# A change to a kernel

A Trainium2 kernel in raw Bass. Each change is traced through the code before it is run; then its result is given, and at the end why.

## The inputs

From the reference program:

~~~python
D_MODEL = 1024
BATCH = 1
SEQ = 512
DEPTH = 2
RET_HEADS = 4
RET_DK = 128
RET_DV = 128
RET_CHUNK = 128
ROPE_BASE = 10000.0
GDN_HEADS = 4
GDN_DK = 128
GDN_DV = 128
GDN_CHUNK = 64
SHORT_CONV = 4
RET_WIDTH = RET_HEADS * RET_DV
GDN_WIDTH = GDN_HEADS * GDN_DV
MIX0_OUT = RET_WIDTH + GDN_WIDTH
MIX0_SPLITS = (RET_HEADS * RET_DK, RET_HEADS * RET_DK, RET_WIDTH, RET_WIDTH,
               GDN_HEADS * GDN_DK, GDN_HEADS * GDN_DK, GDN_WIDTH, GDN_WIDTH,
               GDN_HEADS, GDN_HEADS)
MIX0_IN = sum(MIX0_SPLITS)
D_RNN = D_MODEL
LRU_BLOCKS = 8
LRU_BLOCK = D_RNN // LRU_BLOCKS
LRU_CONV = 4
LRU_C = 8.0
D_FF = ((8 * D_MODEL // 3 + 127) // 128) * 128
FFN_CONV = 3
EPS = 1e-6
N_EVEN = (DEPTH + 1) // 2
N_ODD = DEPTH // 2
HEAD_DIM = 64
SB_HEADS = 8
SWA_HEADS = 8
SWA_KV_HEADS = 2
WINDOW = 128
BLOCK = 128
D_FF_2 = 4 * D_MODEL
ROPE_THETA = 10000.0
NORM_EPS = 1e-6
N_BRANCHES = 2
SB_WIDTH = SB_HEADS * HEAD_DIM
SWA_Q_WIDTH = SWA_HEADS * HEAD_DIM
def setup_inputs(seed=0):
    out = dict(first_inputs(seed))
    for name, value in second_inputs(seed + 1).items():
        if name != "x":
            out[name + "_2"] = value
    return out
def setup_inputs(seed=0):
    import zlib
    import numpy as np
    out = dict(_drawn_inputs(seed))
    spreads = {}
    factors = {'gdn_out_gain': 4.845,
     'lru_b_a': 8.0,
     'lru_b_x': 8.0,
     'ffn_conv_b': 4.536,
     'mix_norm_g_2': 4.674,
     'q_norm_g_2': 8.0,
     'k_norm_g_2': 8.0,
     'sinks_2': 8.0}
    for name, (base, spread) in spreads.items():
        noise = np.random.default_rng([zlib.crc32(name.encode()), seed]).standard_normal(out[name].shape)
        drawn = base * np.exp(spread * noise) if base else spread * noise
        out[name] = __import__('jax').numpy.asarray(drawn.astype(out[name].dtype))
    for name, factor in factors.items():
        out[name] = (out[name] * factor).astype(out[name].dtype)
    return out
~~~

## The kernel

This version passes the check below. Parts that the changes do not touch are left out, as marked.

~~~python
import numpy as np
import concourse.bass as bass
import concourse.mybir as mybir
F32 = mybir.dt.float32
F32R = mybir.dt.float32r
BF16 = mybir.dt.bfloat16
ALU = mybir.AluOpType
ACT = mybir.ActivationFunctionType
AX = mybir.AxisListType
P = 128
T = 512
D = 1024
KT = D // P
TC = T // P
HEADS = 4
DK = 128
FF_TILES = 22
LRU_TILES = 8
LAYERS2 = 2
MLP_GROUPS = 4
EPS = 1e-6
NEG = -1e30
LEVELS = 7
# ... lines 24 to 30 stand in the diff
KEY_AT = [0, T, 2 * T - P, 3 * T - 3 * P]
KEYS = 4 * T - 6 * P
def vector_layout():
    cols, at = {}, 0
    for name, n in (("norm_mix", 2 * KT), ("norm_ffn", 2 * KT), ("norm_final", KT),
                    ("gdn_conv", 4 * 12), ("gdn_gain", 1), ("a_log", HEADS), ("dt_bias", HEADS),
# ... lines 37 to 44 left out
CONST_W = (("ident", P), ("ones", P), ("halves", P), ("tri_le", P), ("neg_tri", P), ("neg_ones", P),
           ("levels", LEVELS * P), ("sb_mask", P), ("swa_mask", 3 * P), ("cos128", T), ("sin128", T),
           ("cos64", T), ("sin64", T), ("ret_decay", HEADS * T))
CON, NCON = {}, 0
for _n, _w in CONST_W:
    CON[_n] = (NCON, _w)
# ... lines 51 to 57 stand in the diff
        for first, n in FF_GROUPS:
            out += [("up", layer, i, j) for i in range(first, first + n) for j in range(2)]
            out += [("down", layer, first, m) for m in range(KT)]
        return out
    units += ffn(0)
    units += [("lru_x", m) for m in range(LRU_TILES)]
# ... lines 64 to 67 left out
    for layer in range(LAYERS2):
# ... lines 69 to 72 left out
        for g in range(MLP_GROUPS):
            units += [("mlp_up", layer, g, i) for i in range(KT)]
            units += [("mlp_down", layer, g, m) for m in range(KT)]
    return units
ORDER = unit_order()
UNIT = {name: n for n, name in enumerate(ORDER)}
# ... lines 79 to 84 stand in the diff
BANK = {name: unit_bank(name) for name in ORDER}
class Done:
    def __init__(self, sem, plan):
        self.sem, self.plan, self.n = sem, plan, 0
    def mark(self, *event):
        self.n += 1
        self.plan[event] = self.n
        return self.sem, 1
    def at(self, *event):
        return self.sem, self.plan.get(event, 1)
    def now(self):
        return self.sem, self.n
class Numbered:
    def __init__(self, sem):
        self.sem = sem
    def mark(self):
        return self.sem, 1
    def at(self, u):
        return self.sem, u + 1
class Arena:
    def __init__(self, nc, name, base):
        self.nc, self.name, self.at = nc, name, base
    def take(self, name, shape, dt=F32):
        size = int(np.prod(shape[1:])) * (2 if dt == BF16 else 4)
        t = self.nc.alloc_sbuf_tensor_at(f"{name}_{self.name}", shape, dt, offset=self.at)
# ... lines 110 to 118 stand in the diff
        self.unit_done = Numbered(nc.alloc_semaphore("unit_done"))
        self.hi_done = Numbered(nc.alloc_semaphore("hi_done"))
# ... lines 121 to 126 stand in the diff
        self.att_loaded = nc.alloc_semaphore("att_loaded")
        self.out_stored = nc.alloc_semaphore("out_stored")
        self.next_hi = self.next_lo = 0
        arena = Arena(nc, "k", nc.sbuf_base + -nc.sbuf_base % 32)
        sbuf = arena.take
        self.raw = sbuf("raw", [P, RAW, UW])
        self.w_hi = sbuf("w_hi", [P, SPLIT, UW], F32R)
        self.w_lo = sbuf("w_lo", [P, SPLIT, UW], F32R)
        self.h = sbuf("h", [P, KT, T])
        self.x_hi = sbuf("x_hi", [P, KT, T], F32R)
        self.x_lo = sbuf("x_lo", [P, KT, T], F32R)
        gates_at = arena.at
        self.y_hi = sbuf("y_hi", [P, KT, T], F32R)
        self.y_lo = sbuf("y_lo", [P, KT, T], F32R)
        self.ssum = sbuf("ssum", [P, T])
        self.vec = sbuf("vec", [P, NVEC])
        self.con = sbuf("con", [P, NSMALL])
        self.sq2 = sbuf("sq", [P, 2, T])
        self.sq = self.sq2[:, 0, :]
# ... lines 146 to 152 stand in the diff
        self.ident, self.ones, self.halves = (self.con[:, CON[n][0]:CON[n][0] + P] for n in ("ident", "ones", "halves"))
    def vcol(self, name, i=0, n=1):
        at = VEC[name] + i
        return self.vec[:, at:at + n]
    def const(self, name):
        at, w = CON[name]
        return self.w_con[:, at:at + w]
def mixer_memory(k):
    take = Arena(k.nc, "mix", k.base).take
    k.cos128, k.sin128, k.decay = take("cos", [P, T]), take("sin", [P, T]), take("decay", [P, T])
    k.tri_le, k.levels = take("tri_le", [P, P]), take("levels", [P, LEVELS, P])
    k.col = {n: take(n, [P, HEADS, TC]) for n in ("beta", "g", "gc", "egl", "tail", "kscale")}
    k.t8 = [take(f"t8{i}", [P, TC, HEADS]) for i in range(3)]
    k.neg_a = take("neg_a", [P, HEADS])
# ... lines 167 to 173 stand in the diff
    k.dec, k.decb, k.expg = [take(n, [P, T]) for n in ("dec", "decb", "expg")]
    k.um, k.xs, k.inv, k.invT = [take(n, [P, T]) for n in ("um", "xs", "inv", "invT")]
    k.kb, k.kt = [take(n, [P, T]) for n in ("kb", "kt")]
    k.state, k.vnew = take("state", [P, P]), take("vnew", [P, P])
    k.mix_lands = [k.mpad[1][:, 3:], k.mpad[0][:, 3:], k.mpad[2][:, 3:], k.gate_d[:]]
# ... lines 179 to 182 left out
    take = Arena(k.nc, "lru", k.base).take
# ... lines 184 to 189 left out
    take = arena.take
# ... lines 191 to 196 left out
    arena.at = shared
# ... lines 198 to 206 left out
    arena.at = shared
    k.g_t = take("g_t", [P, 2, 2, T])
    k.m_hi, k.m_lo = take("m_hi", [P, KT, T], F32R), take("m_lo", [P, KT, T], F32R)
    arena.at = shared
# ... lines 211 to 216 left out
class Fill:
    def __init__(self, units, piece):
        self.units, self.piece, self.at = list(units), piece, 0
    def part(self, n=1):
        for _ in range(n):
            if self.at < PARTS * len(self.units):
                n_unit, at = divmod(self.at, PARTS)
                self.piece(n_unit, self.units[n_unit], at)
                self.at += 1
    def rest(self):
        self.part(PARTS * len(self.units) - self.at)
# ... lines 228 to 230 left out
    for _, j in order:
# ... lines 232 to 239 left out
    for _ in range(parts - 1):
# ... lines 241 to 247 left out
    b, at = [(2, 0), (3, 0), (4, 0), (3, T - P)][j]
# ... lines 249 to 253 left out
def ch(x, c):
    return x[:, c * P:c * P + P]
def by_tile(x):
    return x[:].rearrange("p (c i) -> p c i", c=TC)
def pe_program(k):
    pe, bank = k.nc.tensor, k.bank
    act_done, dve_done, unit_done, lo_done = k.act_done, k.dve_done, k.unit_done, k.lo_done
    mark = k.pe_done.mark
    emptied = {}
# ... lines 263 to 268 left out
    def blocks(u, b, ks, xh, xl, K, made=None):
        if ks[0] == 0:
            pe.wait_ge(*lo_done.at(u))
            if b in emptied:
                by, event = emptied[b]
                pe.wait_ge(*by.at(*event))
        for kk in ks:
            if made:
                pe.wait_ge(*dve_done.at(*made(kk)))
            mm = product(bank[b][:], u % SPLIT, kk, xh[:, kk, :], xl[:, kk, :], kk == 0, kk == K - 1)
        if ks[-1] == K - 1:
            mm.then_inc(*unit_done.mark())
    def project(name, xh, xl, event, K=KT):
        u = UNIT[name]
        blocks(u, BANK[name], range(K), xh, xl, K)
        emptied[BANK[name]] = (dve_done, (event, u))
    def wave(names, xh, xl, event, made, K=KT, between=None):
        for n, name in enumerate(names[:AHEAD]):
            blocks(UNIT[name], BANK[name], range(K - 1), xh, xl, K, made if n == 0 else None)
        if between:
            between()
        for n, name in enumerate(names[:AHEAD]):
            blocks(UNIT[name], BANK[name], [K - 1], xh, xl, K, made if n == 0 else None)
            emptied[BANK[name]] = (dve_done, (event, UNIT[name]))
        for name in names[AHEAD:]:
            project(name, xh, xl, event, K)
    def sum_squares(dst, src, stage):
        pe.wait_ge(*dve_done.at("ssum", stage, KT - 1))
# ... lines 297 to 328 stand in the diff
        v_r, q_r, k_r = k.land_r[2], k.land_r[0], k.land_r[1]
        pe.wait_ge(*dve_done.at("g_rows", hd))
        pe.matmul(bank[5][:], k.ones, rows[:], start=True, stop=True).then_inc(*mark("g_cols", hd))
        fill.part(3)
        pe.wait_ge(*dve_done.at("beta_rows", hd))
        pe.matmul(bank[6][:], k.ones, rows[:], start=True, stop=True).then_inc(*mark("beta_cols", hd))
        pe.wait_ge(*act_done.at("k_sq", hd))
        pe.matmul(bank[3][:], k.ones, k.mrot[:], start=True, stop=True).then_inc(*mark("k_sum", hd))
        pe.wait_ge(*act_done.at("q_sq", hd))
        pe.matmul(bank[7][:], k.ones, k.sq, start=True, stop=True).then_inc(*mark("q_sum", hd))
        pe.wait_ge(*dve_done.at("fill", UNIT["mix", hd, 4]))
        for c in range(TC):
            mm = pe.transpose(ch(bank[2], c), ch(v_r, c), k.ident)
        mm.then_inc(*mark("vr_t", hd))
        fill.part(3)
        fill.part(2)
        pe.wait_ge(*dve_done.at("k_unit", hd))
        for c in range(TC):
            pe.matmul(ch(bank[4], c), ch(k.mk, c), ch(k.mk, c), start=True, stop=True)
            mm = pe.transpose(ch(bank[3], c), ch(k.mk, c), k.ident)
        mm.then_inc(*mark("kk", hd))
        pe.wait_ge(*dve_done.at("q_unit", hd))
        for c in range(TC):
            mm = pe.matmul(ch(bank[5], c), ch(k.mk, c), ch(k.mq, c), start=True, stop=True)
        mm.then_inc(*mark("qk", hd))
        pe.wait_ge(*dve_done.at("um", hd, 0))
        for c in range(TC):
            mm = pe.transpose(ch(bank[6], c), ch(k.um, c), k.ident)
        mm.then_inc(*mark("um_t", hd))
        for lev in range(1, LEVELS):
            pe.wait_ge(*dve_done.at("inv", hd, lev - 1))
            for c in range(TC):
                mm = pe.matmul(ch(bank[4], c), ch(k.um, c), ch(k.inv, c), start=True, stop=True)
            mm.then_inc(*mark("xs", hd, lev))
            fill.part(2)
# ... lines 364 to 396 left out
        for c in range(TC):
# ... lines 398 to 400 left out
            pe.matmul(bank[6][:, 0:P], ch(k.mk, c), k.state[:], start=True, stop=True).then_inc(*mark("ws", hd, c))
            if c == 0:
                pe.wait_ge(*act_done.at("ret_sq", hd))
                pe.matmul(bank[3][:], k.ones, k.sq, start=True, stop=True).then_inc(*mark("ret_sum", hd))
            pe.wait_ge(*dve_done.at("vnew", hd, c))
            pe.matmul(bank[4][:, 0:P], ch(k.kt, c), k.vnew[:], start=True, stop=True).then_inc(*mark("kv", hd, c))
            pe.matmul(ch(bank[7], c), k.state[:], ch(k.mq, c), start=True, stop=False)
            pe.matmul(ch(bank[7], c), k.vnew[:], ch(k.dec, c), start=False, stop=True).then_inc(*mark("o", hd, c))
        pe.wait_ge(*act_done.at("o_sq", hd))
        pe.matmul(bank[2][:], k.ones, k.sq, start=True, stop=True).then_inc(*mark("o_sum", hd))
        fill.rest()
    for hd in range(HEADS):
        more = [("mix", hd + 1, n) for n in range(8)] if hd + 1 < HEADS else []
        mixer_head(hd, Fill(more, fill_piece))
    emptied[2], emptied[3] = (act_done, ("o_root", HEADS - 1)), (act_done, ("ret_root", HEADS - 1))
# ... lines 416 to 418 left out
        for first, n in FF_GROUPS:
# ... lines 420 to 430 left out
    for half in range(2):
        u = UNIT["lru_ax", half]
        pe.wait_ge(*lo_done.at(u))
        for m in range(half * 4, half * 4 + 4):
            pe.wait_ge(*dve_done.at("lru_xr", m))
            for b in range(2):
# ... lines 437 to 439 left out
                elif n in (0, 1):
                    pe.wait_ge(*dve_done.at("pad", UNIT["lru_x", 6 + n]))
                elif n == 5:
                    pe.wait_ge(*act_done.at("scale", "lru"))
                mm = product(bank[2 + n % 6][:], u % SPLIT, n % 8, k.y_hi[:, m, :], k.y_lo[:, m, :], True, True)
                if n % 8 == 7:
                    mm.then_inc(*unit_done.mark())
# ... lines 447 to 449 left out
        emptied[b] = (act_done, ("lru_gate", 10 + b))
# ... lines 451 to 456 left out
    pe.matmul(bank[6][:], k.ones, k.ssum2[:], start=True, stop=True).then_inc(*mark("norm", "final"))
    pe.wait_ge(*dve_done.at("x", "final", KT - 1))
    def stick(layer, pair):
        at = (layer, pair)
        pe.wait_ge(*dve_done.at("fill", UNIT["pair", layer, pair, 2]))
# ... lines 462 to 506 left out
        at = (layer, m)
# ... lines 508 to 549 left out
    def attention(layer):
        first = Fill([("kv", layer, n) for n in range(2)] + [("pair", layer, 0, n) for n in range(4)], fill_piece)
        first.part(8)
        pe.wait_ge(*dve_done.at("fill", UNIT["kv", layer, 1]))
        if layer == 1:
            pe.wait_ge(*act_done.at("scale", ("att", 1)))
# ... lines 556 to 566 left out
    def merge(layer):
        for m in range(KT):
# ... lines 569 to 580 left out
            mm.then_inc(*unit_done.mark())
    for layer in range(LAYERS2):
# ... lines 583 to 587 left out
        for g in range(MLP_GROUPS):
# ... lines 589 to 592 left out
            else:
                for name in ups:
                    project(name, k.x_hi, k.x_lo, "rel")
            wave([("mlp_down", layer, g, m) for m in range(KT)], k.y_hi, k.y_lo, "added",
                 lambda kk: ("mlp_y", layer, g, kk))
        if layer + 1 < LAYERS2:
            sum_squares(bank[7][:], k.ssum, ("att", layer + 1))
            pe.wait_ge(*dve_done.at("x", ("att", layer + 1), KT - 1))
def act_program(k):
    act, bank, vcol = k.nc.scalar, k.bank, k.vcol
    pe_done, dve_done, unit_done, hi_done, lo_done = k.pe_done, k.dve_done, k.unit_done, k.hi_done, k.lo_done
    mark, now = k.act_done.mark, k.act_done.now
    def w_split():
        u = k.next_hi
        if u >= N_UNITS:
            return
        act.wait_ge(k.raw_full[u % RAW], 16 * (u // RAW + 1))
        if u >= SPLIT:
            act.wait_ge(*unit_done.at(u - SPLIT))
        act.activation(k.w_hi[:, u % SPLIT, :], k.raw[:, u % RAW, :], ACT.Copy).then_inc(*hi_done.mark())
        k.next_hi += 1
    def ln_exp_tables():
        act.preload_act_table_set("natural_log_exp_and_others")
    def inverse_root(dst, src, scale, *event):
        act.activation(dst, src, ACT.Ln, scale=scale, bias=k.eps_col[:]).then_inc(*mark())
        act.wait_ge(*now())
        act.activation(dst, dst, ACT.Exp, scale=-0.5).then_inc(*mark(*event))
    def norm(stage):
        ln_exp_tables()
        act.wait_ge(*pe_done.at("norm", stage))
        inverse_root(k.scale[:], bank[7][:], 1.0 / D, "scale", stage)
    def next_x(stage, m, gain, both_gains=False):
        act.activation(k.x_hi[:, m, :], k.h[:, m, :], ACT.Copy, scale=gain).then_inc(*mark("x_hi", stage, m))
# ... lines 626 to 628 left out
        if both_gains:
            if m >= 1:
                act.wait_ge(*dve_done.at("ssum2", stage, m - 1))
            act.activation(k.rstd[:], k.h[:, m, :], ACT.Square,
                           scale=vcol("norm_final", m)).then_inc(*mark("h_sq2", stage, m))
    def down(units, stage=None, gain=None, gain_at=0, both_gains=False):
        for m, name in enumerate(units):
            act.wait_ge(*unit_done.at(UNIT[name]))
            w_split()
# ... lines 638 to 668 stand in the diff
    act.activation(k.t8[1][:], k.t8[0][:], ACT.Abs).then_inc(*mark())
    act.wait_ge(*now())
    act.activation(k.t8[1][:], k.t8[1][:], ACT.Exp, scale=-1.0).then_inc(*mark())
# ... lines 672 to 680 stand in the diff
    first.rest()
    def mixer_head(hd, fill):
        if hd > 0:
            act.wait_ge(*dve_done.at("pj", hd - 1, 3))
        at = CON["ret_decay"][0] + hd * T
        act.dma_start(k.decay[:], k.w_con[:, at:at + T]).then_inc(k.decay_loaded, 16)
# ... lines 687 to 690 left out
        fill.part(3)
# ... lines 692 to 694 left out
        act.activation(k.mrot[:], k.mk[:], ACT.Square).then_inc(*mark("k_sq", hd))
# ... lines 696 to 703 left out
        fill.part(3)
# ... lines 705 to 710 left out
        act.activation(k.vt_r[:], by_tile(bank[2]), ACT.Copy).then_inc(*mark("vr_t", hd))
        fill.part(2)
        for lev in range(1, LEVELS):
            act.wait_ge(*pe_done.at("xs", hd, lev))
            act.activation(k.xs[:], bank[4][:], ACT.Copy).then_inc(*mark("xs", hd, lev))
            fill.part(2)
            if lev < LEVELS - 1:
                fill.part()
# ... lines 719 to 722 left out
        act.activation(k.mrot[:], bank[2][:], ACT.Copy).then_inc(*mark("ret", hd))
        act.activation(k.sq, bank[2][:], ACT.Square).then_inc(*mark("ret_sq", hd))
        for c in range(TC):
# ... lines 726 to 729 left out
            if c == 1:
                act.wait_ge(*dve_done.at("ret", hd))
                act.activation(k.y_hi[:, hd, :], k.mrot[:], ACT.Copy).then_inc(*mark("mix_y", hd))
# ... lines 733 to 737 left out
        act.activation(k.y_hi[:, hd + HEADS, :], k.mv[:], ACT.Copy).then_inc(*mark("mix_y", hd + HEADS))
        fill.rest()
    for hd in range(HEADS):
# ... lines 741 to 743 left out
    def conv_ffn(layer, next_stage, next_gain, next_at):
        norm(("ffn", layer))
        pad, cv = k.ffn_mem[layer]
        for first, n in FF_GROUPS:
            for i in range(first, first + n):
                for j in range(2):
                    u, m = UNIT["up", layer, i, j], i + j * FF_TILES
                    act.wait_ge(*unit_done.at(u))
# ... lines 752 to 755 left out
                    act.activation(cv[j][:], pad[j][:, 2:], ACT.Identity, scale=vcol("ffn_conv", m * 3 + layer * 132 + 2),
                                   bias=vcol("ffn_conv_b", m + layer * 44)).then_inc(*mark("tap", layer, i, j))
# ... lines 758 to 766 left out
    act.activation(k.c8[:, 0, :], vcol("lru_lambda", 0, LRU_TILES), ACT.Abs).then_inc(*mark())
    act.wait_ge(*now())
    act.activation(k.c8[:, 0, :], k.c8[:, 0, :], ACT.Exp, scale=-1.0).then_inc(*mark())
    act.wait_ge(*now())
    act.activation(k.c8[:, 0, :], k.c8[:, 0, :], ACT.Ln, bias=1.0).then_inc(*mark("lam_log"))
    for m in range(LRU_TILES):
        act.wait_ge(*unit_done.at(UNIT["lru_x", m]))
# ... lines 774 to 776 left out
    for half in range(2):
        for m in range(half * 4, half * 4 + 4):
            for b in range(2):
                n = 2 * m + b
                if n % 8 == 7:
                    act.wait_ge(*unit_done.at(UNIT["lru_ax", half]))
                else:
                    act.wait_ge(*pe_done.at("lru_gate", n))
                if b == 0:
                    act.activation(k.rr[:, m, :], bank[2 + n % 6][:], ACT.Sigmoid,
                                   bias=vcol("lru_b_a", m)).then_inc(*mark("lru_gate", n))
                else:
                    if m >= 2:
                        act.wait_ge(*dve_done.at("lru_ix", m - 2))
                    act.activation((k.sq, k.rstd[:])[m % 2], bank[2 + n % 6][:], ACT.Sigmoid,
                                   bias=vcol("lru_b_x", m)).then_inc(*mark("lru_gate", n))
        w_split()
    for m in range(LRU_TILES):
        tanh = (k.sq, k.rstd[:])[m % 2]
        act.wait_ge(*dve_done.at("c8"))
        act.activation(k.aa[:, m, :], k.rr[:, m, :], ACT.Exp, scale=k.c8[:, 1, m:m + 1]).then_inc(*mark("lru_a", m))
# ... lines 798 to 801 left out
        act.activation(tanh, k.rr[:, m, :], ACT.Tanh, scale=k.c8[:, 0, m:m + 1]).then_inc(*mark("lru_tanh", m))
        act.wait_ge(*unit_done.at(UNIT["lru_gate", m]))
        w_split()
        if m % 2 == 1:
            act.wait_ge(*dve_done.at("lru_g", UNIT["lru_gate", m]))
# ... lines 807 to 826 left out
    def stick(layer, pair):
        at = (layer, pair)
        act.wait_ge(*pe_done.at("v_t", *at))
        act.activation(k.vt[:], by_tile(bank[5]), ACT.Copy).then_inc(*mark("vt", *at))
        yield
        for n in range(2 * TC + 1):
            if n < 2 * TC:
# ... lines 834 to 840 left out
                act.activation(e, e, ACT.Exp, scale=-1.0).then_inc(*mark())
# ... lines 842 to 855 left out
    def window(layer, m):
        at = (layer, m)
        act.wait_ge(*dve_done.at("fill", UNIT["pair", layer, m, 3]))
# ... lines 859 to 865 left out
        for half in range(2):
# ... lines 867 to 873 left out
            act.activation(k.st[:, 3, :], k.st[:, 1, :], ACT.Exp,
                           bias=vcol("sinks2", layer * 8 + m + half * 4)).then_inc(*mark("exps", *at, half))
# ... lines 876 to 887 left out
    def attention(layer):
        first = Fill([("kv", layer, n) for n in range(2)] + [("pair", layer, 0, n) for n in range(4)], fill_piece)
        first.part(8)
        act.wait_ge(*dve_done.at("fill", UNIT["kv", layer, 1]))
        act.activation(k.sq, k.wk[:], ACT.Square).then_inc(*mark("wk_sq", layer))
        act.wait_ge(*pe_done.at("wv_t", layer))
        act.activation(k.wvt[:], by_tile(bank[7]), ACT.Copy).then_inc(*mark("wvt", layer))
# ... lines 895 to 898 left out
        first.rest()
        for pair in range(4):
            more = [("pair", layer, pair + 1, n) for n in range(4)] if pair < 3 else []
            interleave(*pair_tasks(stick(layer, pair), window(layer, pair), Fill(more, fill_piece)))
    def merge(layer):
        for m in range(KT):
            j = m % 2
            for gate in range(2):
                u = UNIT["merge", layer, m, gate]
                act.wait_ge(*unit_done.at(u))
                w_split()
# ... lines 910 to 912 left out
            act.wait_ge(*unit_done.at(UNIT["merge", layer, m, 2]))
            w_split()
            act.wait_ge(*dve_done.at("merged", layer, m))
            act.activation(k.m_hi[:, m, :], k.g_t[:, j, 0, :], ACT.Copy).then_inc(*mark("merged_hi", layer, m))
    for layer in range(LAYERS2):
# ... lines 918 to 921 left out
        for g in range(MLP_GROUPS):
            for i in range(KT):
                u, j = UNIT["mlp_up", layer, g, i], i % 2
                act.wait_ge(*unit_done.at(u))
                w_split()
                act.wait_ge(*dve_done.at("rel", u))
                act.activation(k.rel[:, j, :], k.rel[:, j, :], ACT.Square).then_inc(*mark("rel_sq", layer, g, i))
                act.wait_ge(*now())
                act.activation(k.y_hi[:, i, :], k.rel[:, j, :], ACT.Copy).then_inc(*mark("mlp_y", layer, g, i))
            last = g == MLP_GROUPS - 1 and layer + 1 < LAYERS2
            down([("mlp_down", layer, g, m) for m in range(KT)], ("att", layer + 1) if last else None, "mix_norm2",
# ... lines 933 to 941 stand in the diff
    mark, now = dve_done.mark, dve_done.now
    def w_low():
        u = k.next_lo
        if u >= N_UNITS:
            return
        dve.wait_ge(*k.hi_done.at(u))
        dve.tensor_tensor(k.w_lo[:, u % SPLIT, :], k.raw[:, u % RAW, :], k.w_hi[:, u % SPLIT, :].bitcast(F32),
                          ALU.subtract).then_inc(*k.lo_done.mark())
        k.next_lo += 1
    def next_x(stage, m, gain, both_gains=False):
        dve.wait_ge(*act_done.at("x_hi", stage, m))
        dve.scalar_tensor_tensor(k.x_lo[:, m, :], k.h[:, m, :], gain, k.x_hi[:, m, :].bitcast(F32), ALU.mult,
# ... lines 954 to 960 left out
    def norm(stage, following):
        dve.wait_ge(*act_done.at("scale", stage))
        dve.memset(k.ssum[:], 0.0).then_inc(*mark("cleared", following))
    def scaled(dst, src, *event):
        return dve.tensor_tensor(dst, src, k.scale[:], ALU.mult).then_inc(*mark(*event))
    def down(units, stage=None, gain=None, gain_at=0, both_gains=False):
        for m, name in enumerate(units):
            u = UNIT[name]
            dve.wait_ge(*unit_done.at(u))
            dve.tensor_tensor(k.h[:, m, :], k.h[:, m, :], bank[BANK[name]][:], ALU.add).then_inc(*mark("added", u))
            w_low()
            if stage:
# ... lines 973 to 983 stand in the diff
        dve.memset(k.mpad[j][:, 0:3], 0.0).then_inc(*mark())
# ... lines 985 to 991 stand in the diff
            dve.wait_ge(*pe_done.at("vr_t", hd - 1))
        if hd > 0 and n in (5, 6):
            dve.wait_ge(*pe_done.at("score", hd - 1, 3))
# ... lines 995 to 1011 stand in the diff
    dve.wait_ge(*now())
# ... lines 1013 to 1021 stand in the diff
    dve.tensor_tensor(k.col["tail"][:], gl_ps, k.col["gc"][:], ALU.subtract).then_inc(*mark("tail"))
    dve.wait_ge(*act_done.at("tail"))
    dve.tensor_tensor(k.col["kscale"][:], k.col["kscale"][:], k.col["beta"][:], ALU.mult).then_inc(*mark())
    first.rest()
    dve.wait_ge(k.mix_loaded, 64)
    def scaled_tiles(dst, src, name, hd, *event):
        for c in range(TC):
            dve.tensor_scalar(ch(dst, c), src if src.shape[-1] == P else ch(src, c), k.col[name][:, hd, c:c + 1], None,
# ... lines 1030 to 1032 left out
    def mixer_head(hd, fill):
# ... lines 1034 to 1036 left out
        scaled_tiles(rows, k.tri_le[:], "g", hd, "g_rows", hd)
        for j, dst in ((1, k.mk), (0, k.mq), (2, k.mv)):
            w0 = hd * 4 + j * 16
            dve.tensor_scalar(dst[:], k.mpad[j][:, 3:], vcol("gdn_conv", w0 + 3), None, ALU.mult).then_inc(*mark())
            for s in range(3):
                dve.wait_ge(*now())
                dve.scalar_tensor_tensor(dst[:], k.mpad[j][:, s:s + T], vcol("gdn_conv", w0 + s), dst[:], ALU.mult,
                                         ALU.add).then_inc(*mark("conv", hd, j))
            if j == 1:
                dve.wait_ge(*pe_done.at("g_cols", hd))
                for c in range(TC):
                    dve.tensor_scalar(ch(k.dec, c), ch(bank[5], c), k.col["gc"][:, hd, c:c + 1], 0.0, ALU.subtract,
                                      ALU.min).then_inc(*mark("dec_log", hd))
                scaled_tiles(rows, k.ident, "beta", hd, "beta_rows", hd)
                fill.part(3)
        fill.part(3)
# ... lines 1053 to 1056 left out
        dve.tensor_tensor(by_tile(k.dec), by_tile(k.dec), every_tile(k.tri_le[:, None, :]), ALU.mult).then_inc(*mark())
# ... lines 1058 to 1061 left out
        fill.part(2)
# ... lines 1063 to 1065 left out
        dve.wait_ge(*pe_done.at("kk", hd))
        dve.tensor_tensor(big_u[:], bank[4][:], k.decb[:], ALU.mult).then_inc(*mark())
        dve.wait_ge(*now())
        dve.tensor_tensor(by_tile(um), by_tile(big_u), level(0), ALU.mult).then_inc(*mark("um", hd, 0))
# ... lines 1070 to 1074 left out
        dve.tensor_tensor(by_tile(um), by_tile(big_u), level(1), ALU.mult).then_inc(*mark())
        dve.tensor_tensor(by_tile(inv), every_tile(k.ident[:, None, :]), by_tile(bank[6]),
                          ALU.subtract).then_inc(*mark("inv", hd, 0))
        for lev in range(1, LEVELS):
# ... lines 1079 to 1090 left out
            if lev < LEVELS - 1:
                dve.wait_ge(*act_done.at("xs", hd, lev))
                dve.tensor_tensor(by_tile(um), by_tile(big_u), level(lev + 1), ALU.mult).then_inc(*mark())
# ... lines 1094 to 1112 left out
                scaled_tiles(k.expg, bank[2][:], "beta", hd, "vb", hd)
# ... lines 1114 to 1117 left out
        for c in range(TC):
            fill.part()
            dve.wait_ge(*pe_done.at("ws", hd, c))
            dve.tensor_tensor(k.vnew[:], ch(us, c), bank[6][:, 0:P], ALU.subtract).then_inc(*mark("vnew", hd, c))
            dve.wait_ge(*pe_done.at("o", hd, c))
            dve.scalar_tensor_tensor(k.state[:], k.state[:], k.col["egl"][:, hd, c:c + 1], bank[4][:, 0:P], ALU.mult,
                                     ALU.add).then_inc(*mark("state", hd, c + 1))
# ... lines 1125 to 1133 left out
        dve.scalar_tensor_tensor(us[:], bank[7][:], vcol("gdn_gain"), k.rstd[:], ALU.mult, ALU.mult).then_inc(*mark())
        dve.wait_ge(*now())
        dve.tensor_tensor(us[:], us[:], k.mg[:], ALU.mult).then_inc(*mark("o", hd))
        dve.wait_ge(*act_done.at("mix_y", hd + HEADS))
        dve.tensor_tensor(k.y_lo[:, hd + HEADS, :], us[:], k.y_hi[:, hd + HEADS, :].bitcast(F32),
                          ALU.subtract).then_inc(*mark("mix_y", hd + HEADS))
        fill.rest()
    for hd in range(HEADS):
# ... lines 1142 to 1144 left out
    def conv_ffn(layer, next_stage, next_gain, next_at):
# ... lines 1146 to 1149 left out
        for first, n in FF_GROUPS:
            for i in range(first, first + n):
                for j in range(2):
                    u, m = UNIT["up", layer, i, j], i + j * FF_TILES
                    dve.wait_ge(*unit_done.at(u))
# ... lines 1155 to 1174 left out
    dve.tensor_scalar(k.c8[:, 1, :], vcol("lru_lambda", 0, LRU_TILES), -1.0, 0.0, ALU.mult, ALU.max).then_inc(*mark())
# ... lines 1176 to 1181 left out
    for m in range(LRU_TILES):
        u, j = UNIT["lru_x", m], m % 2
        dve.wait_ge(*unit_done.at(u))
# ... lines 1185 to 1201 left out
    for m in range(LRU_TILES):
# ... lines 1203 to 1208 left out
        dve.wait_ge(*unit_done.at(u))
# ... lines 1210 to 1223 left out
    dve.tensor_tensor(k.both_gains[:], vcol("norm_final", 0, KT), vcol("mix_norm2", 0, KT), ALU.mult).then_inc(*mark("both_gains"))
    conv_ffn(1, "final", "norm_final", 0)
    dve.wait_ge(k.att_loaded, 96)
    dve.tensor_copy(k.id_b[:], k.ident).then_inc(*mark())
# ... lines 1228 to 1230 left out
    dve.tensor_tensor(k.scale[:], k.rstd[:], k.rstd[:], ALU.mult).then_inc(*mark())
    dve.wait_ge(*now())
    dve.tensor_tensor(k.scale[:], k.scale[:], bank[6][:], ALU.mult).then_inc(*mark("scale_sq"))
    dve.wait_ge(*act_done.at("scale", "final"))
    dve.tensor_tensor(k.scale[:], k.scale[:], k.rstd[:], ALU.mult).then_inc(*mark("scale_final"))
    dve.wait_ge(*now())
    for kk in range(KT):
# ... lines 1238 to 1240 left out
        at = (layer, pair)
# ... lines 1242 to 1277 left out
        at = (layer, m)
# ... lines 1279 to 1312 left out
    def attention(layer):
        def fill_piece(n, name, at):
# ... lines 1315 to 1323 left out
            dve.wait_ge(*unit_done.at(u))
            dve.scalar_tensor_tensor(dst[:], bank[BANK[name]][:], factor, k.scale[:], ALU.mult,
                                     ALU.mult).then_inc(*mark("fill", u))
            w_low()
        first = Fill([("kv", layer, n) for n in range(2)] + [("pair", layer, 0, n) for n in range(4)], fill_piece)
# ... lines 1329 to 1339 left out
        for pair in range(4):
            more = [("pair", layer, pair + 1, n) for n in range(4)] if pair < 3 else []
            interleave(*pair_tasks(stick(layer, pair), window(layer, pair), Fill(more, fill_piece)))
    def merge(layer):
        for m in range(KT):
            j = m % 2
            for gate in range(2):
                u = UNIT["merge", layer, m, gate]
                dve.wait_ge(*unit_done.at(u))
                scaled(k.g_t[:, j, gate, :], bank[gate][:], "gate", u)
                w_low()
            dve.wait_ge(*act_done.at("gates", layer, m, 1))
            dve.wait_ge(*unit_done.at(UNIT["merge", layer, m, 2]))
# ... lines 1353 to 1358 left out
            w_low()
# ... lines 1360 to 1362 left out
    for layer in range(LAYERS2):
# ... lines 1364 to 1367 left out
        for g in range(MLP_GROUPS):
            for i in range(KT):
                u, j = UNIT["mlp_up", layer, g, i], i % 2
                dve.wait_ge(*unit_done.at(u))
                dve.scalar_tensor_tensor(k.rel[:, j, :], bank[i % 4][:], 0.0, k.scale[:], ALU.max,
                                         ALU.mult).then_inc(*mark("rel", u))
                w_low()
# ... lines 1375 to 1377 left out
            last = g == MLP_GROUPS - 1 and layer + 1 < LAYERS2
            down([("mlp_down", layer, g, m) for m in range(KT)], ("att", layer + 1) if last else None, "mix_norm2",
                 layer * KT + KT)
        if layer + 1 < LAYERS2:
            norm(("att", layer + 1), ("mlp", layer + 1))
# ... lines 1383 to 1389 stand in the diff
        sp.dma_start(k.raw[:, u % RAW, :], k.wstream[u]).then_inc(k.raw_full[u % RAW], 16)
def emit(nc, plans, *args):
    k = Kernel(nc, plans, *args)
    memory(k)
    sp_program(k)
# ... lines 1395 to 1397 left out
def build(scratch, nc, *args):
    plans = {}
    copies = [scratch.dram_tensor(f"scratch{n}", a.shape, F32, kind="ExternalInput").ap() for n, a in enumerate(args)]
    emit(scratch, plans, *copies)
    emit(nc, plans, *args)
def column_blocks(w):
    K, M = w.shape
    u = w.reshape(K // P, P, M // P, P).transpose(2, 1, 0, 3).reshape(M // P, P, K)
# ... lines 1406 to 1411 stand in the diff
            units["mix", hd, n] = w[j * 4 + hd]
    for m, x in enumerate(column_blocks(a["ret_gdn_w_out"][0])):
        units["mix_out", m] = x
    for layer in range(2):
        up = column_blocks(a["ffn_w_up"][layer])
        for first, n in FF_GROUPS:
# ... lines 1418 to 1420 left out
            for m, x in enumerate(column_blocks(a["ffn_w_down"][layer][first * P:(first + n) * P])):
                units["down", layer, first, m] = x
    w = column_blocks(a["lru_w_in"][0])
    for m in range(LRU_TILES):
        units["lru_x", m], units["lru_gate", m] = w[LRU_TILES + m], w[m]
    for half in range(2):
        units["lru_ax", half] = np.concatenate([x[0][n] for n in range(half * 4, half * 4 + 4)
                                                for x in (a["lru_w_a"], a["lru_w_x"])], axis=1)
    for m, x in enumerate(column_blocks(a["lru_w_out"][0])):
        units["lru_out", m] = x
    order = [h * 64 + d for m in range(4) for h in (m, m + 4) for d in range(64)]
    for layer in range(LAYERS2):
        w_in = a["w_in_2"][layer]
        w = column_blocks(np.concatenate([w_in[:, :1536], w_in[:, 1536:2048][:, order], w_in[:, 2048:]], axis=1))
        both = column_blocks(np.concatenate([a["w_branch_sb_2"][layer], a["w_branch_swa_2"][layer][order]], axis=0))
# ... lines 1436 to 1443 left out
        for m, x in enumerate(column_blocks(a["w_out_2"][layer])):
            units["out2", layer, m] = x
        up = column_blocks(a["w_up_2"][layer])
        for g in range(MLP_GROUPS):
            for i in range(KT):
                units["mlp_up", layer, g, i] = up[g * 8 + i]
            for m, x in enumerate(column_blocks(a["w_down_2"][layer][g * 1024:(g + 1) * 1024])):
                units["mlp_down", layer, g, m] = x
    return units
def pack_stream(a):
    units = unit_arrays(a)
    return np.stack([units[name] for name in ORDER])
def pack_vectors(a):
# ... lines 1457 to 1464 left out
        return np.concatenate([x.T, x.T], axis=0)
    parts = [("norm_mix", cols(a["norm_mix"])), ("norm_ffn", cols(a["norm_ffn"])),
             ("norm_final", cols(a["norm_final"])), ("gdn_conv", taps(a["gdn_conv_w"][0])),
             ("gdn_gain", cols(a["gdn_out_gain"][0])), ("a_log", spread(a["gdn_a_log"][0])),
             ("dt_bias", spread(a["gdn_dt_bias"][0])), ("lru_conv", taps(a["lru_conv_w"][0])),
             ("lru_conv_b", cols(a["lru_conv_b"])), ("lru_b_a", cols(a["lru_b_a"])),
             ("lru_b_x", cols(a["lru_b_x"])), ("lru_lambda", cols(a["lru_lambda"])),
             ("ffn_conv", np.concatenate([taps(a["ffn_conv_w"][n]) for n in range(2)], axis=1)),
# ... lines 1473 to 1475 left out
    packed = np.zeros((P, NVEC), np.float32)
    for name, x in parts:
        packed[:, VEC[name]:VEC[name] + x.shape[1]] = x
    return packed
def constants():
    r = np.arange(P)
    j, i = r[:, None], r[None, :]
    c = {"ident": np.eye(P), "ones": np.ones((P, P)), "halves": (j // 64 == i // 64),
         "tri_le": j <= i, "neg_tri": -1.0 * (j >= i), "neg_ones": -np.ones((P, P))}
# ... lines 1485 to 1488 left out
    c["levels"] = np.concatenate(lev, axis=1)
    c["sb_mask"] = np.where(j < i, 0.0, NEG)
    c["swa_mask"] = np.concatenate([np.full((P, P), NEG), np.where(i > j, 0.0, NEG), np.where(i <= j, 0.0, NEG)], axis=1)
    pos = np.arange(T, dtype=np.float32)
    f = (np.float32(10000.0) ** (-np.arange(64, dtype=np.float32) / np.float32(64))).astype(np.float32)
    ang = (pos[:, None] * f[None, :]).astype(np.float32).astype(np.float64).T
    c["cos128"] = np.concatenate([np.cos(ang)] * 2, axis=0)
    c["sin128"] = np.concatenate([np.sin(ang), -np.sin(ang)], axis=0)
    f = (1.0 / (np.float32(10000.0) ** (np.arange(0, 64, 2, dtype=np.float32) / np.float32(64)))).astype(np.float32)
    ang = (pos[:, None] * f[None, :]).astype(np.float32).astype(np.float64).T
    c["cos64"] = np.concatenate([np.cos(ang)] * 4, axis=0)
    c["sin64"] = np.concatenate([np.sin(ang), -np.sin(ang)] * 2, axis=0)
    rel = np.arange(T)[None, :] - np.arange(P)[:, None]
    d = []
    for hd in range(HEADS):
        lg = np.log1p(-np.exp2(-5.0 - hd))
        d.append(np.where(rel >= 0, np.exp(lg * np.maximum(rel, 0)) * DK ** -0.5, 0.0))
    c["ret_decay"] = np.concatenate(d, axis=1)
    return np.concatenate([np.asarray(c[n], np.float32) for n, _ in CONST_W], axis=1)
def host_arrays(inputs):
# ... lines 1509 to 1515 stand in the diff
    }
def kernel(**inputs):
    import concourse.bacc as bacc
    from concourse.bass_utils import run_bass_kernel_spmd
    nc = bacc.Bacc("TRN2", target_bir_lowering=False, num_devices=1)
    arrays = host_arrays(inputs)
    args = [nc.dram_tensor(name, x.shape, F32, kind="ExternalInput").ap() for name, x in arrays.items()]
    args.append(nc.dram_tensor("outT", (P, KT, T), F32, kind="ExternalOutput").ap())
    build(bacc.Bacc("TRN2", target_bir_lowering=False, num_devices=1), nc, *args)
    r = run_bass_kernel_spmd(nc, [arrays], core_ids=[0])
    return np.ascontiguousarray(r.results[0]["outT"].transpose(1, 0, 2).reshape(D, T).T.reshape(1, T, D))
~~~

## The check

Each version is built for the chip and then run in the instruction-level simulator with its race detector on. The run must end, and the outputs must be finite and agree with the reference within bounds. A version can fail by a data race, a semaphore race, a deadlock, NaN or inf, wrong values, a read of memory that it has not written, or a refusal by the build. The simulator fills memory that was never written with NaN and refuses most reads of bytes that still belong to an earlier tile.

## Change 1, to the kernel above

~~~diff
--- before.py
+++ after.py
@@ -24,7 +24,7 @@
 RAW = 4
 SPLIT = 4
 AHEAD = 3
-X_PARTS = 4
+X_PARTS = 8
 UW = KT * P
 PARTS = KT // 2
 FF_GROUPS = [(0, 8), (8, 8), (16, 6)]
@@ -51,7 +51,7 @@
     NCON += _w
 NSMALL = 3 * P
 def unit_order():
-    units = [("mix", hd, n) for hd in range(HEADS) for n in range(8)]
+    units = [("ba",)] + [("mix", hd, n) for hd in range(HEADS) for n in range(8)]
     units += [("mix_out", m) for m in range(KT)]
     def ffn(layer):
         out = []
@@ -79,6 +79,10 @@
 N_UNITS = len(ORDER)
 def unit_bank(name):
     kind, *at = name
+    if kind == "ba":
+        return 2
+    if kind == "mix" and at[0] == 0:
+        return (0, 1, 4, 5)[at[1] % 4]
     if kind in ("mix", "merge", "pair", "kv"):
         return at[-1] % 2
     return (2 * at[1] + at[2] if kind == "up" else at[-1]) % 4
@@ -110,9 +114,9 @@
         self.at += -(-size // 32) * 32
         return t
 class Kernel:
-    def __init__(self, nc, plans, wstream, w_ba, w_vec, w_con, xT, out):
+    def __init__(self, nc, plans, wstream, w_vec, w_con, xT, out):
         self.nc = nc
-        self.wstream, self.w_ba, self.w_vec, self.w_con, self.xT, self.out = wstream, w_ba, w_vec, w_con, xT, out
+        self.wstream, self.w_vec, self.w_con, self.xT, self.out = wstream, w_vec, w_con, xT, out
         self.pe_done = Done(nc.alloc_semaphore("pe_done"), plans.setdefault("pe", {}))
         self.act_done = Done(nc.alloc_semaphore("act_done"), plans.setdefault("act", {}))
         self.dve_done = Done(nc.alloc_semaphore("dve_done"), plans.setdefault("dve", {}))
@@ -121,6 +125,7 @@
         self.lo_done = Numbered(nc.alloc_semaphore("lo_done"))
         self.raw_full = [nc.alloc_semaphore(f"raw_full{s}") for s in range(RAW)]
         self.x_loaded = [nc.alloc_semaphore(f"x_loaded{n}") for n in range(X_PARTS)]
+        self.vec_loaded = nc.alloc_semaphore("vec_loaded")
         self.small_loaded = nc.alloc_semaphore("small_loaded")
         self.mix_loaded = nc.alloc_semaphore("mix_loaded")
         self.decay_loaded = nc.alloc_semaphore("decay_loaded")
@@ -146,7 +151,6 @@
         self.eps_col = sbuf("eps_col", [P, 1])
         self.rstd = sbuf("rstd", [P, T])
         self.scale = sbuf("scale", [P, T])
-        self.w_small = sbuf("w_small", [P, KT, 2 * HEADS])
         self.base = arena.at
         self.lru_g = Arena(nc, "k", gates_at).take("lru_g", [P, KT, T])
         self.bank = [nc.alloc_psum_tensor(f"bank{b}", [P, T], F32) for b in range(8)]
@@ -167,7 +171,6 @@
     k.mpad = [take(f"pad{j}", [P, T + 3]) for j in range(3)]
     k.gate_d = take("gate_d", [P, T])
     k.land_r = [take(f"land_r{j}", [P, T]) for j in range(4)]
-    k.ba, k.scale_col = take("ba", [P, TC, 2 * HEADS]), take("scale_col", [P, TC])
     k.mq, k.mk, k.mv, k.mg, k.mrot = [take(n, [P, T]) for n in ("q", "k", "v", "g", "rot")]
     k.vt_r = take("vt_r", [P, TC, P])
     k.pj = take("pj", [P, KEYS])
@@ -297,32 +300,32 @@
         pe.matmul(dst, k.ones, src[:], start=True, stop=True).then_inc(*mark("norm", stage))
     def x_made(stage):
         return lambda kk: ("x", stage, kk)
+    begun = [("ba",), ("mix", 0, 0), ("mix", 0, 1)]
+    for kk in range(KT):
+        pe.wait_ge(*dve_done.at("x", "mix", kk))
+        for name in begun:
+            blocks(UNIT[name], BANK[name], [kk], k.x_hi, k.x_lo, KT)
+    for name in begun[1:]:
+        emptied[BANK[name]] = (dve_done, ("fill", UNIT[name]))
+    pe.wait_ge(k.small_loaded, 16)
     sum_squares(bank[7][:], k.ssum, "mix")
-    pe.wait_ge(*dve_done.at("x", "mix", KT - 1))
-    pe.wait_ge(k.small_loaded, 48)
-    for c in range(TC):
-        for kk in range(KT):
-            for part in (k.x_hi, k.x_lo):
-                pe.wait_ge(*dve_done.at("x", "mix", kk))
-                pe.matmul(bank[2][:, c * 8:c * 8 + 8], part[:, kk, c * P:c * P + P].bitcast(F32), k.w_small[:, kk, :],
-                          start=kk == 0 and part is k.x_hi, stop=kk == KT - 1 and part is k.x_lo)
-    pe.wait_ge(*act_done.at("scale", "mix"))
-    for c in range(TC):
-        mm = pe.transpose(ch(bank[3], c), ch(k.scale, c), k.ident)
-    mm.then_inc(*mark("scale_t"))
     def fill_piece(n, name, at):
         u = UNIT[name]
         blocks(u, BANK[name], range(2 * at, 2 * at + 2), k.x_hi, k.x_lo, KT)
         if at == PARTS - 1:
             emptied[BANK[name]] = (dve_done, ("fill", u))
-    first = Fill([("mix", 0, n) for n in range(8)], fill_piece)
+    first = Fill([("mix", 0, n) for n in range(2, 8)], fill_piece)
     first.part(4)
-    first.part(4)
+    pe.wait_ge(*dve_done.at("ba"))
+    for c in range(TC):
+        mm = pe.transpose(ch(bank[3], c), ch(k.mrot, c), k.ident)
+    mm.then_inc(*mark("ba_t"))
+    first.part(8)
     pe.wait_ge(k.mix_loaded, 64)
     pe.wait_ge(*dve_done.at("g"))
     g2 = k.col["g"][:].rearrange("p h c -> p (h c)")
-    pe.matmul(bank[3][:, 0:HEADS * TC], k.tri_le[:], g2, start=True, stop=True)
-    pe.matmul(bank[4][:, 0:HEADS * TC], k.ones, g2, start=True, stop=True).then_inc(*mark("g_sums"))
+    pe.matmul(bank[6][:, 0:HEADS * TC], k.tri_le[:], g2, start=True, stop=True)
+    pe.matmul(bank[7][:, 0:HEADS * TC], k.ones, g2, start=True, stop=True).then_inc(*mark("g_sums"))
     first.rest()
     def mixer_head(hd, fill):
         rows = k.xs
@@ -638,31 +641,32 @@
             if stage:
                 act.wait_ge(*dve_done.at("added", UNIT[name]))
                 next_x(stage, m, k.both_gains[:, m:m + 1] if both_gains else vcol(gain, gain_at + m), both_gains)
-    act.dma_start(k.vec[:], k.w_vec).then_inc(k.small_loaded, 16)
+    act.dma_start(k.vec[:], k.w_vec).then_inc(k.vec_loaded, 16)
+    for n in range(X_PARTS):
+        act.dma_start(k.h[:, n, :], k.xT[:, n, :]).then_inc(k.x_loaded[n], 16)
     act.dma_start(k.con[:], k.w_con[:, 0:NSMALL]).then_inc(k.small_loaded, 16)
-    for n in range(X_PARTS):
-        part = slice(n * KT // X_PARTS, (n + 1) * KT // X_PARTS)
-        act.dma_start(k.h[:, part, :], k.xT[:, part, :]).then_inc(k.x_loaded[n], 16)
-    act.dma_start(k.w_small[:], k.w_ba).then_inc(k.small_loaded, 16)
     act.dma_start(k.cos128[:], k.const("cos128")).then_inc(k.mix_loaded, 16)
     act.dma_start(k.sin128[:], k.const("sin128")).then_inc(k.mix_loaded, 16)
     act.dma_start(k.tri_le[:], k.const("tri_le")).then_inc(k.mix_loaded, 16)
     act.dma_start(k.levels[:], k.const("levels")).then_inc(k.mix_loaded, 16)
-    for _ in range(SPLIT):
-        w_split()
-    act.wait_ge(k.small_loaded, 48)
+    act.wait_ge(k.vec_loaded, 16)
     for m in range(KT):
-        act.wait_ge(k.x_loaded[m * X_PARTS // KT], 16)
+        if m < SPLIT:
+            w_split()
+        act.wait_ge(k.x_loaded[m], 16)
         next_x("mix", m, vcol("norm_mix", m))
     act.wait_ge(*dve_done.at("eps"))
     norm("mix")
     def fill_piece(n, name, at):
         if at == PARTS - 1:
             w_split()
-    first = Fill([("mix", 0, n) for n in range(8)], fill_piece)
+    for name in (("ba",), ("mix", 0, 0), ("mix", 0, 1)):
+        act.wait_ge(*unit_done.at(UNIT[name]))
+        w_split()
+    first = Fill([("mix", 0, n) for n in range(2, 8)], fill_piece)
     first.part(4)
-    act.wait_ge(*dve_done.at("ba"))
-    act.activation(k.col["beta"][:].rearrange("p h c -> p c h"), k.ba[:, :, 0:HEADS],
+    act.wait_ge(*pe_done.at("ba_t"))
+    act.activation(k.col["beta"][:].rearrange("p h c -> p c h"), by_tile(bank[3])[:, :, 0:HEADS],
                    ACT.Sigmoid).then_inc(*mark("beta"))
     ln_exp_tables()
     act.wait_ge(*dve_done.at("dt"))
@@ -672,9 +676,9 @@
     act.wait_ge(*now())
     act.activation(k.t8[1][:], k.t8[1][:], ACT.Ln, bias=1.0).then_inc(*mark())
     act.activation(k.neg_a[:], vcol("a_log", 0, HEADS), ACT.Exp).then_inc(*mark("neg_a"))
-    first.part(4)
+    first.part(8)
     act.wait_ge(*dve_done.at("tail"))
-    act.activation(k.col["egl"][:], bank[4][:, 0:HEADS * TC].rearrange("p (h c) -> p h c", h=HEADS),
+    act.activation(k.col["egl"][:], bank[7][:, 0:HEADS * TC].rearrange("p (h c) -> p h c", h=HEADS),
                    ACT.Exp).then_inc(*mark())
     act.activation(k.col["kscale"][:], k.col["gc"][:], ACT.Exp).then_inc(*mark())
     act.activation(k.col["tail"][:], k.col["tail"][:], ACT.Exp).then_inc(*mark("tail"))
@@ -933,9 +937,10 @@
                  layer * KT + KT)
         if layer + 1 < LAYERS2:
             norm(("att", layer + 1))
-    act.wait_ge(*dve_done.at("added", UNIT["mlp_down", LAYERS2 - 1, MLP_GROUPS - 1, KT - 1]))
-    act.dma_start(k.out, k.h[:]).then_inc(k.out_stored, 16)
-    act.wait_ge(k.out_stored, 16)
+    for m in range(KT):
+        act.wait_ge(*dve_done.at("added", UNIT["mlp_down", LAYERS2 - 1, MLP_GROUPS - 1, m]))
+        act.dma_start(k.out[:, m, :], k.h[:, m, :]).then_inc(k.out_stored, 16)
+    act.wait_ge(k.out_stored, 16 * KT)
 def dve_program(k):
     dve, bank, vcol = k.nc.vector, k.bank, k.vcol
     pe_done, act_done, dve_done, unit_done = k.pe_done, k.act_done, k.dve_done, k.unit_done
@@ -973,11 +978,11 @@
                 next_x(stage, m, k.both_gains[:, m:m + 1] if both_gains else vcol(gain, gain_at + m), both_gains)
     dve.memset(k.ssum[:], 0.0).then_inc(*mark("cleared", "mix"))
     dve.memset(k.eps_col[:], EPS).then_inc(*mark("eps"))
-    for _ in range(SPLIT):
-        w_low()
-    dve.wait_ge(k.small_loaded, 48)
+    dve.wait_ge(k.vec_loaded, 16)
     for m in range(KT):
-        dve.wait_ge(k.x_loaded[m * X_PARTS // KT], 16)
+        if m < SPLIT:
+            w_low()
+        dve.wait_ge(k.x_loaded[m], 16)
         next_x("mix", m, vcol("norm_mix", m))
     norm("mix", ("ffn", 0))
     for j in range(3):
@@ -985,7 +990,7 @@
     def fill_piece(n, name, at):
         if at < PARTS - 1:
             return
-        u, hd = UNIT[name], name[1]
+        u, hd, n = UNIT[name], name[1], name[2]
         if hd > 0 and n == 3:
             dve.wait_ge(*act_done.at("gate", hd - 1))
         if hd > 0 and n == 4:
@@ -995,17 +1000,16 @@
         dve.wait_ge(*unit_done.at(u))
         scaled(k.mix_lands[n], bank[BANK[name]][:], "fill", u)
         w_low()
-    first = Fill([("mix", 0, n) for n in range(8)], fill_piece)
-    dve.wait_ge(*pe_done.at("scale_t"))
-    dve.tensor_copy(k.scale_col[:], by_tile(bank[3])[:, :, 0]).then_inc(*mark())
-    dve.wait_ge(*now())
+    dve.wait_ge(*unit_done.at(UNIT["ba",]))
+    scaled(k.mrot[:], bank[BANK["ba",]][:], "ba")
+    w_low()
+    begun = Fill([("mix", 0, n) for n in range(2)], fill_piece)
+    begun.rest()
+    first = Fill([("mix", 0, n) for n in range(2, 8)], fill_piece)
+    first.part(4)
+    dve.wait_ge(*act_done.at("beta"))
     for c in range(TC):
-        dve.tensor_scalar(k.ba[:, c, :], bank[2][:, c * 8:c * 8 + 8], k.scale_col[:, c:c + 1], None,
-                          ALU.mult).then_inc(*mark("ba"))
-    first.part(4)
-    dve.wait_ge(*now())
-    for c in range(TC):
-        dve.tensor_tensor(k.t8[0][:, c, :], k.ba[:, c, HEADS:2 * HEADS], vcol("dt_bias", 0, HEADS),
+        dve.tensor_tensor(k.t8[0][:, c, :], ch(bank[3], c)[:, HEADS:2 * HEADS], vcol("dt_bias", 0, HEADS),
                           ALU.add).then_inc(*mark("dt"))
     dve.wait_ge(*act_done.at("neg_a"))
     dve.scalar_tensor_tensor(k.t8[2][:], k.t8[0][:], 0.0, k.t8[1][:], ALU.max, ALU.add).then_inc(*mark())
@@ -1013,9 +1017,9 @@
     for c in range(TC):
         dve.scalar_tensor_tensor(k.col["g"][:, :, c], k.t8[2][:, c, :], -1.0, k.neg_a[:], ALU.mult,
                                  ALU.mult).then_inc(*mark("g"))
-    first.part(4)
-    gl_ps = bank[4][:, 0:HEADS * TC].rearrange("p (h c) -> p h c", h=HEADS)
-    gc_ps = bank[3][:, 0:HEADS * TC].rearrange("p (h c) -> p h c", h=HEADS)
+    first.part(8)
+    gl_ps = bank[7][:, 0:HEADS * TC].rearrange("p (h c) -> p h c", h=HEADS)
+    gc_ps = bank[6][:, 0:HEADS * TC].rearrange("p (h c) -> p h c", h=HEADS)
     dve.wait_ge(*pe_done.at("g_sums"))
     dve.tensor_copy(k.col["gc"][:], gc_ps).then_inc(*mark())
     dve.wait_ge(*now())
@@ -1383,7 +1387,7 @@
 def sp_program(k):
     sp = k.nc.sync
     for u in range(N_UNITS):
-        if u == 2:
+        if u == 3:
             sp.wait_ge(k.x_loaded[X_PARTS - 1], 16)
         if u >= RAW:
             sp.wait_ge(*k.lo_done.at(u - RAW))
@@ -1406,6 +1410,8 @@
     return u if K == UW else np.concatenate([u, np.zeros((M // P, P, UW - K), w.dtype)], axis=2)
 def unit_arrays(a):
     units = {}
+    w = a["ret_gdn_w_in"][0][:, 4096:]
+    units["ba",] = column_blocks(np.concatenate([w, np.zeros((D, P - w.shape[1]), w.dtype)], axis=1))[0]
     w = column_blocks(a["ret_gdn_w_in"][0][:, :4096])
     for hd in range(HEADS):
         for n, j in enumerate((5, 4, 6, 7, 2, 0, 1, 3)):
@@ -1509,7 +1515,6 @@
     a = {k: np.asarray(v) for k, v in inputs.items()}
     return {
         "wstream": pack_stream(a),
-        "w_ba": np.ascontiguousarray(a["ret_gdn_w_in"][0][:, 4096:].reshape(KT, P, 2 * HEADS).transpose(1, 0, 2)),
         "vectors": pack_vectors(a),
         "constants": constants(),
         "xT": np.ascontiguousarray(a["x"][0].T.reshape(KT, P, T).transpose(1, 0, 2)),
~~~

### Trace

1. The hunks in order.
 - `X_PARTS` goes 4 to 8, giving eight `x_loaded` semaphores.
 - `("ba",)` becomes unit 0, so every other unit number rises by one.
 - `unit_bank` gives `ba` bank 2 and head 0 banks (0, 1, 4, 5).
 - `Kernel` loses `w_ba` and `w_small` and gains `vec_loaded`. `k.ba` and `k.scale_col` go.
 - PE starts units 0 to 2 per k-tile, then transposes `k.mrot` into bank 3. The g sums move to banks 6 and 7.
 - ACT reorders loads and splits, reads beta from bank 3 and egl from bank 7, and stores the output in eight DMAs.
 - DVE interleaves `w_low`, scales `ba` into `mrot`, reads dt from bank 3, and indexes `mix_lands` by `name[2]`.
 - SP holds back at u == 3. The host packs `ba` padded to 128 columns.

2. Names and shapes. `units["ba",]` has key `("ba",)`, as have `ORDER`, `UNIT` and `BANK`; `kind, *at = name` leaves `at` empty and returns 2 before any index. The `ba` matrix is [1024, 128], so `column_blocks(...)[0]` is [128, 1024] = [P, UW]. The host dict order is wstream, vectors, constants, xT, followed by out; that matches the new `__init__`. Closed.

3. Values of `ba`. The weight block is stationary and `x` moves, as for the other units, so bank 2 holds column j of `ba` on partition j over 512 tokens. `scaled(k.mrot[:], bank[2])` writes all 128 x 512 values, rows 8 to 127 being zero. Each transpose gives bank 3 [token, column] at c*128. `by_tile(bank[3])[:, :, 0:HEADS]` is beta and `ch(bank[3], c)[:, HEADS:2 * HEADS]` is the dt input, the same column order as the old `k.ba`. The row scale is applied before the transpose rather than after, which is the same product.

4. Does the begin loop cycle? At kk=0 PE waits `x` 0, then `lo_done` >= 1, 2, 3. DVE runs `w_low` 0, `next_x` 0, `w_low` 1, `next_x` 1, `w_low` 2. ACT runs `w_split` 0, x 0, and so on. None of these needs PE, as u < SPLIT. `w_split` 3 needs raw slot 3, which SP loads after `x_loaded[7]`; ACT issues all x DMAs before its loop. At kk=7 the stops mark `unit_done` 1, 2, 3 for units 0, 1, 2. PE issues these in unit order and the Trainium skill's TensorE page says MATMULs complete in program order, so `Numbered.at(u)` holds.

5. Three open accumulation groups: the PSUM page warns that a second start clears bits over the bank. These groups are in banks 2, 0 and 1, one each, so no group's bits are cleared by another.

6. Split counts afterwards. ACT's three waits are on units 0, 1, 2 and split 4, 5, 6; `first.part(4)` splits 7, which needs `unit_done` of unit 3 (mix 0 2). PE runs unit 3 with `lo_done` >= 4, already given by DVE m=3. DVE's `w_low` 4 follows `ba`, 5 and 6 follow the two begun fills, and 7 follows mix 0 2. SP's u=4 waits `lo_done` of 0. Each unit still yields one further split on both sides.

7. Does the middle cycle? PE runs unit 3, waits DVE `ba`, and marks `ba_t`. DVE's `ba` needs `scale` and unit 0. ACT's `scale` needs PE `norm`, which precedes unit 3. ACT then takes `ba_t` and marks beta; DVE waits beta and marks dt; ACT goes to neg_a; DVE marks g. PE meanwhile runs units 4 and 5 (mix 0 3, 0 4): `lo_done` 5 and 6 come before DVE waits on beta, and bank 0 needs fill of mix 0 0, also earlier. PE then waits g. ACT's `part(8)` needs units 4 and 5, and DVE's `part(8)` fills them. `g_sums` follows and `first.rest()` runs units 6, 7, 8; `w_low` 8 is done after mix 0 3 fills. No cycle.

8. Bank reuse in head 0. Units run in banks 0, 1, 4, 5, 0, 1, 4, 5; `emptied` is set for each by the begun lines or `fill_piece`. Bank 5 next takes `g_cols` after `g_rows`, which DVE issues after `first.rest()`. Bank 4 takes `kk` after `k_unit`, later still. Bank 2's `ba` read precedes fill of mix 0 4 on DVE, which `vr_t` waits past (its hd is 0). All hold through the DVE count, which includes each earlier marked instruction.

9. Removing PE's wait on `act_done.at("scale", "mix")`: does `g_sums` overwrite bank 7 while ACT reads it for the norm? PE waits `g`; DVE's g follows `neg_a`, whose ACT count includes the norm's Ln. Ordered. In bank 7, DVE's tail subtraction marks `tail` before ACT reads egl. In bank 3, ACT's sigmoid and DVE's dt reads could collide, but `dve.wait_ge(*act_done.at("beta"))` separates them. `k_sum` rewrites bank 3 after `k_sq`, behind the DVE conv.

10. DVE's removed `now()` waits. The dt adds read only bank 3 and `vec`. `t8[2]` reads `t8[0]` after `neg_a`, which ACT marks after waiting `dt`, so the DVE page's warning about unsynchronised read-after-write is met. `at("dt")` gives the last of the four marks.

11. Constants. `vec` is awaited by ACT and DVE on `vec_loaded`, a one-DMA semaphore. `con` is awaited only by PE, `pe.wait_ge(k.small_loaded, 16)`, before the first use of `ones`. DVE's use of `ident` in `beta_rows` follows `ba_t` through beta, hence the load. `small_loaded` also has one DMA, so 16 means all landed.

12. `mrot` reuse. PE's transposes finish before beta; DVE's later instructions follow beta, and ACT's `k_sq` write follows `ba_t` in ACT order. No stale read or overwrite.

13. `mix_lands[n]`: the first fill starts at 2, so the Fill index would be off by two; `u, hd, n = UNIT[name], name[1], name[2]` corrects it. For later heads the two agree.

14. Output. Each store waits `added` for its m, and no printed line writes that slice of `h` later. Eight DMAs sum to 128 and the only wait is `16 * KT`, the full total.

15. Space falls by 256 bytes before `k.base` and by 160 inside the mixer arena, shifting overlaps between phases slightly. The lines ordering those phases are left out; nothing printed depends on the exact overlap.

16. Forecast: the version should pass. The riskiest new access is bank 3 shared by PE, ACT and DVE in the `ba` path, closed by the waits on `ba_t` and `beta`; the bank 7 reuse is closed by `neg_a` ahead of `g`. The residual risk is the shifted aliasing and unseen lines.

Verdict before the run: it passes the check (chance of passing: 87 in 100).

### Result

The version passed the check. It also gave the right result on a Trainium2 chip.

## Why change 1 passed

A near version failed with a data race:

~~~text
PsumBankConflict: PSUM bank conflict (core 0): DVE READ(bank3) and the earlier Activation READ(bank3) both use PSUM bank 3, partitions 0-31, and nothing orders them: the earlier instruction is Activation instruction #41 and engine DVE is only synchronized with Activation instructions through #40.
Prior Instruction I-14092 : ACT Activation wait:S[pe_done]>=2 out=[dt.float32@beta_mix_74_set:[[16, 128], [1, 4], [4, 4]]] in=[dt.float32@bank3_set:[[512, 128], [128, 4], [1, 4]], 0, 1, 0] func=ActivationFunctionType.Sigmoid  update:S[act_done]++1
[cut]
~~~

From that version to this one:

~~~diff
--- before.py
+++ after.py
@@ -1008,5 +1008,5 @@
     first = Fill([("mix", 0, n) for n in range(2, 8)], fill_piece)
     first.part(4)
-    dve.wait_ge(*pe_done.at("ba_t"))
+    dve.wait_ge(*act_done.at("beta"))
     for c in range(TC):
         dve.tensor_tensor(k.t8[0][:, c, :], ch(bank[3], c)[:, HEADS:2 * HEADS], vcol("dt_bias", 0, HEADS),
~~~

The weak place is bank 3 after `ba_t`. ACT reads beta from it, `by_tile(bank[3])[:, :, 0:HEADS]`, and DVE reads the dt input from `ch(bank[3], c)[:, HEADS:2 * HEADS]`. The columns differ but the bank and partitions are the same. `dve.wait_ge(*act_done.at("beta"))` keeps DVE's reads behind the Sigmoid. ACT itself waits for `ba_t`, so the same wait also puts DVE behind PE's transposes.

The near version had `dve.wait_ge(*pe_done.at("ba_t"))` there. Both engines were then released by the same PE mark (the message shows `wait:S[pe_done]>=2`, counting `norm` as 1 and `ba_t` as 2), with nothing between them. The message names that pair: the Sigmoid, Activation #41, reads bank 3, and DVE is synchronised only through #40.

The rule comes from both the message and the Trainium skill's PSUM page: two engines may not access one bank and 32-partition quadrant at once, and two reads count. That page also reports wrong data and status 1004 on trn2 for such pairs; the near version on a chip is not run. The passing kernel before the change had DVE write beta's scaled input to `k.ba` in SBUF, so ACT did not read PSUM for it.

The trace in hindsight. Step 9 decided it: it saw that the Sigmoid and the dt reads "could collide" and closed this with the wait on `beta`, exactly the line by which the near version differs. Step 6's splits 4 to 7, step 7's units 6, 7, 8, step 14's 128 and step 15's 256 and 160 bytes all recount. Steps 12 and 15 leaned on left-out lines, for other uses of `k.mrot` and for the phases that share memory; the pass settles those doubts for the simulator, and the reported chip result was right as well.

To carry over. When a change makes two engines read one PSUM tile that a third engine has just written, check that one reader waits for the other's completion: waits by both on the writer leave their reads unordered, even in disjoint columns.
